# A change to a kernel

A Trainium2 kernel in Tile. Each change is traced through the code before it is run; then its result is given, and at the end why.

## The inputs

From the reference program:

~~~python
D_MODEL = 1024
BATCH = 1
SEQ = 1024
DEPTH = 1
HEAD_DIM = 64
MIX_WIDTH = D_MODEL
A_HEADS = MIX_WIDTH // (2 * HEAD_DIM)
A_KV_HEADS = max(1, A_HEADS // 4)
B_HEADS = MIX_WIDTH // HEAD_DIM - A_HEADS
A_WIDTH = A_HEADS * HEAD_DIM
A_KV_WIDTH = A_KV_HEADS * HEAD_DIM
B_WIDTH = B_HEADS * HEAD_DIM
IN_WIDTH = A_WIDTH + 2 * A_KV_WIDTH + 3 * B_WIDTH
IN_SPLITS = (A_WIDTH, A_WIDTH + A_KV_WIDTH, A_WIDTH + 2 * A_KV_WIDTH,
             A_WIDTH + 2 * A_KV_WIDTH + B_WIDTH, A_WIDTH + 2 * A_KV_WIDTH + 2 * B_WIDTH)
ROPE_THETA = 10000.0
GRID_W = 64
Q_BLOCK = 128
DILATED_PATTERNS = ((128, 1), (512, 4), (2048, 16))
SUBSEQ_BLOCK = 64
N_GROUPS = 4
EXPERTS_PER_GROUP = 8
N_EXPERTS = N_GROUPS * EXPERTS_PER_GROUP
TOP_K = 2
D_EXPERT = D_MODEL // 2
MOE_BLOCK = 512
EPS = 1e-6
NEG_INF = -1e30
kernel_name = "hymba_axial_gqa_longnet_hmoe_encoder"
_drawn_inputs = setup_inputs
def setup_inputs(seed: int = 0) -> dict:
    key = jax.random.key(seed)
    ks = jax.random.split(key, 20)
    f32 = jnp.float32
    def nrm(k, shape, scale):
        return jax.random.normal(k, shape, f32) * scale
    def gain(k, shape):
        return 1.0 + 0.02 * jax.random.normal(k, shape, f32)
    return {
        "x": jax.random.normal(ks[0], (BATCH, SEQ, D_MODEL), f32),
        "norm1_g": gain(ks[1], (DEPTH, D_MODEL)),
        "w_in": nrm(ks[2], (DEPTH, D_MODEL, IN_WIDTH), D_MODEL ** -0.5),
        "q_norm_g": gain(ks[3], (DEPTH, HEAD_DIM)),
        "k_norm_g": gain(ks[4], (DEPTH, HEAD_DIM)),
        "out_norm_a_g": gain(ks[5], (DEPTH, A_WIDTH)),
        "out_norm_b_g": gain(ks[6], (DEPTH, B_WIDTH)),
        "w_out": nrm(ks[7], (DEPTH, MIX_WIDTH, D_MODEL), MIX_WIDTH ** -0.5),
        "norm2_g": gain(ks[8], (DEPTH, D_MODEL)),
        "router_group_w": nrm(ks[9], (DEPTH, D_MODEL, N_GROUPS), D_MODEL ** -0.5),
        "router_group_b": nrm(ks[10], (DEPTH, N_GROUPS), 0.01),
        "router_expert_w": nrm(ks[11], (DEPTH, D_MODEL, N_EXPERTS), D_MODEL ** -0.5),
        "router_expert_b": nrm(ks[12], (DEPTH, N_EXPERTS), 0.01),
        "w_gate": nrm(ks[13], (DEPTH, N_EXPERTS, D_MODEL, D_EXPERT), D_MODEL ** -0.5),
        "w_up": nrm(ks[14], (DEPTH, N_EXPERTS, D_MODEL, D_EXPERT), D_MODEL ** -0.5),
        "w_down": nrm(ks[15], (DEPTH, N_EXPERTS, D_EXPERT, D_MODEL), D_EXPERT ** -0.5),
        "final_norm_g": gain(ks[16], (D_MODEL,)),
    }
def setup_inputs(seed=0):
    import zlib
    import numpy as np
    out = dict(_drawn_inputs(seed))
    spreads = {}
    factors = {'q_norm_g': 2.941,
     'k_norm_g': 3.447,
     'out_norm_a_g': 3.767,
     'out_norm_b_g': 3.562,
     'norm2_g': 2.99,
     'router_group_b': 4.781,
     'router_expert_b': 5.988,
     'final_norm_g': 2.862}
    for name, (base, spread) in spreads.items():
        noise = np.random.default_rng([zlib.crc32(name.encode()), seed]).standard_normal(out[name].shape)
        drawn = base * np.exp(spread * noise) if base else spread * noise
        out[name] = __import__('jax').numpy.asarray(drawn.astype(out[name].dtype))
    for name, factor in factors.items():
        out[name] = (out[name] * factor).astype(out[name].dtype)
    return out
~~~

## The kernel

This version passes the check below. Parts that the changes do not touch are left out, as marked.

~~~python
import math
from contextlib import ExitStack
import numpy as np
import concourse.bass as bass
import concourse.tile as tile
from concourse import mybir
from concourse.bass import ds
from concourse._compat import with_exitstack
F32 = mybir.dt.float32
F32R = mybir.dt.float32r
BF = mybir.dt.bfloat16
I32 = mybir.dt.int32
U32 = mybir.dt.uint32
AF = mybir.ActivationFunctionType
OP = mybir.AluOpType
AX = mybir.AxisListType
P = 128
S = 1024
D = 1024
NT = S // P
HD = 64
NE = 32
FE = 512
EPS = 1e-6
NEG = -1e30
FAR = 1 << 20
RATE = 2.4
RATE_O = 1.5
RA = 3
RC = 17
KR = 5
PAT = (1, 0, 1, 1, 1, 1, 1, 0)
RB = 6
MAXC = 1024
def _window(j):
    return min(max(128 * j - 64, 0), S - 256)
def _tables():
    p = np.arange(P)
    tok = 128 * np.arange(NT)[None, :] + p[:, None]
    def inv_freq(dim):
        e = np.arange(0, dim, 2, dtype=np.float32) / np.float32(dim)
        return np.float32(1.0) / np.power(10000.0, e.astype(np.float64)).astype(np.float32)
    def rot(ang):
        c, s = np.cos(ang.astype(np.float64)), np.sin(ang.astype(np.float64))
        return np.concatenate([c, c, -s, s], -1).astype(np.float32)
    fa, fb = inv_freq(32), inv_freq(64)
    row, col = (tok // 64).astype(np.float32), (tok % 64).astype(np.float32)
    tab_a = rot(np.concatenate([row[..., None] * fa, col[..., None] * fa], -1))
    tab_b = rot(tok.astype(np.float32)[..., None] * fb)
    def add(mult):
        return np.where(mult == 2, 8 * math.log(2.0), np.where(mult == 1, 0.0, NEG)).astype(np.float32)
    q = np.arange(256)
    cls = []
    for t in range(2):
        k = 128 * t + p
        near = np.abs(k[:, None] - q[None, :]) <= 64
        same = (k[:, None] - q[None, :]) % 4 == 0
        cls.append(add(near.astype(int) + same))
    band = []
    for j in (0, 1, 1, 7):
        near = np.abs((128 * j + p)[:, None] - (_window(j) + q)[None, :]) <= 64
        band.append(add(near.astype(int)))
    masks = np.stack(cls + band, 1)
    eye = np.eye(P, dtype=np.float32)
    tri = (p[:, None] < p[None, :]).astype(np.float32)
    small = np.zeros((P, 64), np.float32)
    small[:, 0:32] = np.arange(32)
    small[:, 32] = 128.0 * (1 + p // 32)
    small[:, 33] = 128.0 * (5 + p // 32)
    small[:, 34] = p % 32
    small[:, 35] = p
    small[:, 36:60] = -0.5
    small[:, 60:64] = p[:, None] // 32 == np.arange(4)
    slots = np.broadcast_to(np.arange(P, dtype=np.float32), (P, P))
    mats = np.concatenate([eye, tri, small, slots], 1)
    back = (p[None, None, :] == 4 * (p % 32)[:, None, None] + np.arange(4)[None, :, None]).astype(np.float32)
    return {"tab_a": tab_a, "tab_b": tab_b, "masks": masks.astype(np.float32), "mats": mats, "back": back}
def _dram(t, offset, ap):
    return bass.AP(tensor=t.tensor, offset=t.offset + offset, ap=ap)
def _all(t, n, offset=0):
    return _dram(t, offset, [[0, P], [1, n]])
def _tokens(t, j):
    return t[0, P * j:P * j + P]
@with_exitstack
def tile_encoder(ctx, tc, I, out, dbg=None):
    nc = tc.nc
    V, A, G, T = nc.vector, nc.scalar, nc.gpsimd, nc.tensor
    def act(o, i, f=AF.Copy, **kw):
        A.activation(o, i, f, **kw)
    def rstd(o, ss, n):
        G.tensor_scalar(o, ss, 1.0 / n, EPS, op0=OP.mult, op1=OP.add)
        return G.tensor_tensor(o, o, small[:, 36:36 + o.shape[1]], op=OP.pow).ins
    def split(hi, lo, src, eng=None):
        act(hi, src)
        (eng or V).tensor_tensor(lo, src, hi, op=OP.subtract)
    def dump(name, ap, b=None):
        if dbg is not None and name in dbg:
            d = dbg[name]
            nc.sync.dma_start(d if b is None else d[:, 512 * b:512 * b + 512], ap)
    const = ctx.enter_context(tc.tile_pool(name="const", bufs=1))
    dram = ctx.enter_context(tc.tile_pool(name="dram", bufs=1, space=bass.MemoryType.DRAM))
    psum = {}
    def banks_for(stack, **bufs):
        psum.clear()
        pool = stack.enter_context(tc.tile_pool(name="psum", bufs=1, space=bass.MemoryType.PSUM))
        for tag, n in bufs.items():
            psum[tag] = (pool, n)
    def bank(tag, shape, dt=F32, name=None):
        pool, n = psum[tag]
        return pool.tile(shape, dt, tag=tag, name=name or f"ps_{tag}", bufs=n)
    mats = const.tile([P, 448], F32, name="mats")
    A.dma_start(mats, I["mats"])
    eye, tri, small, slots = mats[:, 0:128], mats[:, 128:256], mats[:, 256:320], mats[:, 320:448]
    eyer = const.tile([P, P], F32R, name="eyer")
    V.tensor_copy(eyer, eye)
    trib = const.tile([P, P], BF, name="trib")
    V.tensor_copy(trib, tri)
    oneb = const.tile([P, P], BF, name="oneb")
    V.memset(oneb, 1.0)
    bq_d = dram.tile([8, P, NT, 3 * HD], F32, name="bq_d")
    bk_d = dram.tile([8, P, NT, 2 * HD], F32, name="bk_d")
    bv_d = dram.tile([S, 512], F32, name="bv_d")
    xn_d = dram.tile([S, D], F32, name="xn_d")
    y_d = dram.tile([S, D], F32, name="y_d")
    slot_d = [dram.tile([MAXC * NE, 2], I32, name=f"slot_d{i}") for i in range(4)]
    more_d = dram.tile([256, 4], I32, name="more_d")
    count = const.tile([1, 1], I32, name="count")
    proj = ctx.enter_context(tc.tile_pool(name="proj", bufs=1))
    q_a = proj.tile([P, NT, 512], F32, name="q_a")
# ... lines 130 to 133 left out
    inp = inx.enter_context(tc.tile_pool(name="inp", bufs=1, side="right"))
    inp2 = inx.enter_context(tc.tile_pool(name="inp2", bufs=3, side="right"))
    u_hi = [inp.tile([P, 8, P], F32R, name=f"uh{j}") for j in range(NT)]
    u_lo = [inp.tile([P, 8, P], F32R, name=f"ul{j}") for j in range(NT)]
    tab_b = inp.tile([P, NT, 128], F32, name="tab_b")
    tab_q = inp.tile([P, NT, 128], F32, name="tab_q")
    kst = att.enter_context(tc.tile_pool(name="kst", bufs=2))
# ... lines 141 to 144 left out
    def load_chunk(n):
        w_raw[n] = []
        for kk in range(4):
            raw = inp2.tile([P, 2, 256], F32, name="raw", bufs=5)
            nc.sync.dma_start(raw, _dram(I["w_in"], kk * 256 * 2304 + chunks[n][2],
                                         [[2304, P], [P * 2304, 2], [1, 256]]))
            w_raw[n].append(raw)
    def split_chunk(n):
        w_in[n] = []
        for kk in range(4):
            wh = inp2.tile([P, 2, 256], F32R, name="wih", bufs=6)
            wl = inp2.tile([P, 2, 256], F32R, name="wil", bufs=6)
            split(wh, wl, w_raw[n][kk])
            w_in[n].append((wh, wl))
    def rotary(q, tab, tmp):
        heads = q.shape[2]
        t = tmp.rearrange("p (j h a d) -> p j h a d", j=2, a=2, d=32)[:, :, :heads]
        for j in range(2):
            qv = q[:, j].rearrange("p h (a d) -> p h a d", a=2)
            for a in range(2):
                s = tab[:, j, None, 64 + 32 * a:96 + 32 * a].to_broadcast([P, heads, 32])
                V.tensor_tensor(t[:, j, :, a], qv[:, :, 1 - a], s, op=OP.mult)
        for j in range(2):
            c = tab[:, j, None, 0:64].to_broadcast([P, heads, HD])
            V.tensor_tensor(q[:, j], q[:, j], c, op=OP.mult)
            V.tensor_tensor(q[:, j], q[:, j], t[:, j].rearrange("p h a d -> p h (a d)"), op=OP.add)
    def norm_rotary(q, tab):
        heads = q.shape[2]
        tmp = inp2.tile([P, 512], F32, name="rot", bufs=1)
        t = tmp.rearrange("p (j h d) -> p j h d", j=2, d=HD)[:, :, :heads]
        r = inp2.tile([P, 2, 8], F32, name="rq")
        rv = r.rearrange("p n (j h) -> p n j h", j=2)[:, :, :, :heads]
        for j in range(2):
            G.tensor_tensor(t[:, j], q[:, j], q[:, j], op=OP.mult)
            V.tensor_reduce(rv[:, 0, j], t[:, j], axis=AX.X, op=OP.add)
            rstd(rv[:, 1, j], rv[:, 0, j], HD)
        rotary(q, tab, tmp)
        for j in range(2):
            V.tensor_tensor(q[:, j], q[:, j], rv[:, 1, j, :, None].to_broadcast([P, heads, HD]), op=OP.mult)
    def job(n, jp):
        ps = bank("ip", [P, 2, 256])
        for k in range(8):
# ... lines 187 to 192 left out
            yield
        what, c0, _ = chunks[n]
        js = slice(2 * jp, 2 * jp + 2)
        if what == "kv":
            act(kv_a[:, js], ps)
            norm_rotary(kv_a[:, js, 0:128].rearrange("p j (h d) -> p j h d", d=HD), tab_k[:, js])
        elif what == "qa":
            act(q_a[:, js, c0:c0 + 256], ps)
            norm_rotary(q_a[:, js, c0:c0 + 256].rearrange("p j (h d) -> p j h d", d=HD), tab_q[:, js])
        else:
            t = inp2.tile([P, 2, 256], F32, name="stage", bufs=2)
            act(t, ps)
            if what < 2:
                tmp = inp2.tile([P, 512], F32, name="rot", bufs=1)
                rotary(t.rearrange("p j (h d) -> p j h d", d=HD), tab_b[:, js], tmp)
            if what == 2:
                nc.sync.dma_start(bv_d[256 * jp:256 * jp + 256, c0:c0 + 256].rearrange("(j p) c -> p j c", p=P), t)
            else:
                th = inp2.tile([P, 2, 256], F32R, name="sth", bufs=1)
                tl = t.bitcast(F32R)
                split(th, tl, t)
                for part, src in enumerate((th, th, tl) if what == 0 else (tl, th)):
                    to = (bq_d, bk_d)[what][c0 // 64:c0 // 64 + 4, :, js, HD * part:HD * part + HD]
                    for jj in range(2):
                        nc.sync.dma_start(to[:, :, jj].rearrange("h p d -> p h d"),
                                          src[:, jj].bitcast(F32).rearrange("p (h d) -> p h d", d=HD))
        yield
    def run(g):
        for _ in g:
            pass
    def flipped(dst, src, rows):
        for b in range(2):
            ps = bank("x", [P, 4, P], F32R)
            for i in range(4):
                T.transpose(ps[:rows, i], src[:, 4 * b + i], eyer)
            act(dst[:rows, 512 * b:512 * b + 512].rearrange("p (j i) -> p j i", j=4), ps[:rows])
            yield
    def keys(src, kst, tmp):
        st = tmp.tile([P, NT, 2, HD], F32R, name="k_st", bufs=1)
        split(st[:, :, 0], st[:, :, 1], src)
        k2 = kst.tile([P, S], F32R, name="k2")
        k1 = kst.tile([66, S], F32R, name="k1")
        with tc.issue_after(rows_x[NT - 1][2]):
            G.memset(k1[64:66].bitcast(F32), 1.0)
        yield from flipped(k2, st.rearrange("p j a d -> p j (a d)"), P)
        act(k1[0:64], k2[0:64])
        yield
        return k2, k1
    def queries(src, qst):
        qh = qst.tile([P, NT, 2, HD], F32R, name="q_st", bufs=1)
        ql = qst.tile([P, NT, 66], F32R, name="ql_st")
        act(qh, src[:, :, None, :].to_broadcast([P, NT, 2, HD]))
        V.tensor_tensor(ql[:, :, 0:64], src, qh[:, :, 0], op=OP.subtract)
        q2 = qst.tile([P, S], F32R, name="q2")
        yield from flipped(q2, qh.rearrange("p j a d -> p j (a d)"), P)
        return q2, ql
    def shifts(ql, m, qst):
        t = qst.tile([P, NT], F32, name="negm")
        V.tensor_scalar(t, m, -1.0, None, op0=OP.mult)
        V.tensor_copy(ql[:, :, 64], t)
        V.tensor_tensor(ql[:, :, 65], t, ql[:, :, 64], op=OP.subtract)
        q1 = qst.tile([66, S], F32R, name="q1")
        yield from flipped(q1, ql, 66)
        return q1
    first = ExitStack()
    f1 = first.enter_context(tc.tile_pool(name="f1", bufs=1))
    f2 = first.enter_context(tc.tile_pool(name="f2", bufs=2))
    tab_k = f1.tile([P, NT, 128], F32, name="tab_k")
    kv_a = f1.tile([P, NT, 256], F32, name="kv_a")
    g1 = f1.tile([P, D], F32, name="g1")
    rows_x = {}
    def first_sums(j):
        x = f2.tile([P, D], F32, name="x", bufs=3)
        nc.sync.dma_start(x, _tokens(I["x"], j))
        ss = f2.tile([P, 2], F32, name="ss", bufs=3)
        junk = f2.tile([P, D], BF, name="junk", bufs=1)
        act(junk, x, AF.Square, accum_out=ss[:, 0:1])
        rows_x[j] = x, ss, rstd(ss[:, 1:2], ss[:, 0:1], D)
# ... lines 271 to 275 left out
    gq = f1.tile([P, 4, HD], F32, name="gq")
# ... lines 277 to 279 left out
    for j in range(NT):
# ... lines 281 to 285 left out
        u = f2.tile([P, D], F32, name="u")
# ... lines 287 to 292 left out
        if j == 1:
            split_chunk(0)
            with tc.issue_after(rows_x[2][2]):
                for n in range(2):
                    for a in range(2):
                        G.tensor_copy(gq[:, 2 * n + 1, 32 * a:32 * a + 32], gq[:, 2 * n, 32 - 32 * a:64 - 32 * a])
                G.tensor_tensor(tab_k, tab_q, gb[:, 1][:, None, :].to_broadcast([P, NT, 128]), op=OP.mult)
                G.tensor_tensor(tab_q, tab_q, gb[:, 0][:, None, :].to_broadcast([P, NT, 128]), op=OP.mult)
        if j % 2:
            run(job(0, j // 2))
    load_chunk(1)
    split_chunk(1)
    init = f1.tile([P, NE * MAXC // P, 2], I32, name="init")
    with tc.issue_after(rows_x[NT - 1][2]):
        G.memset(init, 0)
        G.iota(init[:, :, 0], pattern=[[1, NE * MAXC // P]], base=FAR, channel_multiplier=NE * MAXC // P)
        for t in slot_d:
            G.dma_start(t.rearrange("(p i) f -> p i f", p=P), init)
    kv = {}
    def prepare_keys():
        for g in range(2):
            k2, k1 = yield from keys(kv_a[:, :, 64 * g:64 * g + 64], kst, f1)
            v = kst.tile([P, NT, P], F32R, name="v_st")
            split(v[:, :, 0:64], v[:, :, 64:128], kv_a[:, :, 128 + 64 * g:192 + 64 * g])
            kv[g] = k2, k1, v
            yield
# ... lines 319 to 324 left out
    dump("kv_a", kv_a)
    first.close()
    def rest_of_projection():
        for n in range(2, 9):
            if n not in w_raw:
                load_chunk(n)
            split_chunk(n)
            if n + 1 < 9:
                load_chunk(n + 1)
            for jp in range(4):
                yield from job(n, jp)
    turn = [0]
    def weights(p, s, pp, share):
        ph = pp.tile([P, 512], F32R, name="ph", bufs=3)
        pl = pp.tile([P, 512], F32R, name="pl", bufs=3)
        act(p, s, AF.Exp, scale=0.125)
        act(ph, p)
        turn[0] += share
        e = V
        if turn[0] >= 1:
            e, turn[0] = G, turn[0] - 1
        e.tensor_tensor(pl, p, ph, op=OP.subtract)
        return ph, pl
    def attend(n, stages, steps, ahead, pace):
        state, at = {}, {}
        def stage(k, h):
            state[h] = yield from stages[k](h, state.get(h))
        def advance(g, times):
            for _ in range(times):
                if next(g, g) is g:
                    return False
            return True
# ... lines 357 to 378 left out
    qst = att.enter_context(tc.tile_pool(name="qst", bufs=2))
    pp = att.enter_context(tc.tile_pool(name="pp", bufs=2))
    onef = const.tile([P, 2], F32, name="onef")
    V.memset(onef, 1.0)
    eye2 = const.tile([P, HD], F32, name="eye2")
    V.tensor_tensor(eye2, eye[:, 0:64], eye[:, 64:128], op=OP.add)
    def prepare_a(h, _):
        k2, k1, v = kv[h // 4]
        q2, ql = yield from queries(q_a[:, :, 64 * h:64 * h + 64], qst)
        m2 = qst.tile([P, NT, 2], F32, name="m2")
# ... lines 389 to 394 left out
        m = qst.tile([P, NT], F32, name="m")
# ... lines 396 to 398 left out
    def steps_a(h, state):
# ... lines 400 to 402 left out
        for b in range(2):
            qs = slice(512 * b, 512 * b + 512)
            st = {}
            def front(kt, qs=qs, st=st):
# ... lines 407 to 410 left out
                p = pp.tile([P, 512], F32, name="p", bufs=3)
# ... lines 412 to 414 left out
                elif kt == 1:
                    st["s"] = pp.tile([P, 512], F32, name="psum")
                    G.tensor_tensor(st["s"], st["p"], p, op=OP.add)
                else:
                    G.tensor_tensor(st["s"], st["s"], p, op=OP.add)
            def back(kt, b=b, st=st):
                if kt == 0:
# ... lines 422 to 426 left out
                if kt == NT - 1:
                    o = pp.tile([P, 512], F32, name="o")
# ... lines 429 to 433 left out
                    r = pp.tile([P, 4], F32, name="rden")
                    V.reciprocal(r, ps[:, :, 64])
                    V.tensor_tensor(q_a[:, 4 * b:4 * b + 4, 64 * h:64 * h + 64], ps[:, :, 0:64],
                                    r[:, :, None].to_broadcast([P, 4, HD]), op=OP.mult)
            todo += [(lambda kt=kt, f=front: f(kt), lambda kt=kt, f=back: f(kt)) for kt in range(NT)]
        return todo
# ... lines 440 to 442 left out
    while side is not None:
        next(turns, None)
        due += RATE
        while due >= 1:
            due -= 1
            if next(side, side) is side:
                side = None
                break
    inx.close()
    obp = ctx.enter_context(tc.tile_pool(name="obp", bufs=1, side="right"))
    o_b = [obp.tile([P, 2, 512], F32, name=f"o_b{i}") for i in range(4)]
    attb = ExitStack()
    kst2 = attb.enter_context(tc.tile_pool(name="kst2", bufs=3, side="right"))
    qst2 = attb.enter_context(tc.tile_pool(name="qst2", bufs=2, side="right"))
    pp2 = attb.enter_context(tc.tile_pool(name="pp2", bufs=2, side="right"))
    mcon = attb.enter_context(tc.tile_pool(name="mcon", bufs=1, side="right"))
    masks = mcon.tile([P, 6, 256], F32, name="masks")
    A.dma_start(masks, I["masks"])
    mask_c, mask_w = masks[:, 0:2], masks[:, 2:6]
    back_m = mcon.tile([P, 4, P], F32, name="back")
    A.dma_start(back_m, I["back"])
    own = small[:, 60:64]
    groups = {0: (0, 0, 448), 1: (3, 320, 512), 2: (6, 704, 320)}
    k_st = [mcon.tile([P, NT, 2 * HD], F32R, name=f"k_st{i}") for i in range(2)]
    q_st = [mcon.tile([P, NT, 3 * HD + 2], F32R, name=f"q_st{i}") for i in range(2)]
    k1s = [mcon.tile([66, S], F32R, name=f"k1_{i}") for i in range(2)]
    v_ws = [mcon.tile([P, NT, 65], F32, name=f"v_w{i}") for i in range(2)]
    v_cs = [mcon.tile([P, 4, 2, 65], F32, name=f"v_c{i}") for i in range(2)]
# ... lines 471 to 476 left out
    def prepare_b(h, _):
# ... lines 478 to 482 left out
        k2 = kst2.tile([P, S], F32R, name="k2")
        yield from flipped(k2, k, P)
        q2 = qst2.tile([P, S], F32R, name="q2", bufs=3)
        yield from flipped(q2, q[:, :, 0:128], P)
        mc = qst2.tile([P, 4, 2], F32, name="mc", bufs=3)
        junk = qst2.tile([P, 256], F32, name="junk", bufs=1)
        for c in range(4):
# ... lines 490 to 492 left out
            for t in range(2):
                V.tensor_tensor_reduce(junk, ps[:, t], mask_c[:, t], 1.0, NEG, op0=OP.add, op1=OP.max,
                                       accum_out=mc[:, c, t:t + 1])
            yield
        return k2, q2, mc
    def finish_b(h, state):
# ... lines 499 to 503 left out
        mw = qst2.tile([P, NT], F32, name="mw")
        junk = qst2.tile([P, 256], F32, name="junk", bufs=1)
        mx = qst2.tile([P, 4, 4, 2], F32, name="mx")
        V.tensor_tensor(mx, mc[:, :, None, :].to_broadcast([P, 4, 4, 2]),
                        own[:, None, :, None].to_broadcast([P, 4, 4, 2]), op=OP.mult)
        pm = bank("x", [P, 4, 2])
        for c in range(4):
            T.matmul(pm, back_m[:, c], mx[:, c], start=(c == 0), stop=(c == 3))
        m = qst2.tile([P, NT], F32, name="m")
        V.tensor_copy(m.rearrange("p (t i) -> p t i", t=2), pm.rearrange("p i t -> p t i"))
        yield
        for j0 in range(0, NT, 2):
# ... lines 516 to 519 left out
            for t in range(2):
                w = 0 if j0 + t == 0 else 3 if j0 + t == NT - 1 else 1
                V.tensor_tensor_reduce(junk, ps[:, t], mask_w[:, w], 1.0, NEG, op0=OP.add, op1=OP.max,
                                       accum_out=mw[:, j0 + t:j0 + t + 1])
            yield
# ... lines 525 to 528 left out
        t = qst2.tile([P, NT], F32, name="negm")
        V.tensor_tensor(m, m, mw, op=OP.max)
        V.tensor_scalar(t, m, -1.0, None, op0=OP.mult)
        V.tensor_copy(q[:, :, 192], t)
        V.tensor_tensor(q[:, :, 193], t, q[:, :, 192], op=OP.subtract)
        q1 = qst2.tile([66, S], F32R, name="q1")
        yield from flipped(q1, q[:, :, 128:194], 66)
        return k2, k1, q2, q1, v_w, v_c
    def steps_b(h, state):
        k2, k1, q2, q1, v_w, v_c = state
        st = {}
        def masked(ps, mask):
            p = pp2.tile([P, 512], F32, name="p", bufs=3)
            V.tensor_tensor(p, ps.rearrange("p a b -> p (a b)"), mask.rearrange("p a b -> p (a b)"), op=OP.add)
            act(p, p, AF.Exp, scale=0.125)
            return p
        def front_c(c):
            ps = bank("b", [P, 2, 256])
            for t in range(2):
                ks = slice(512 * t + c, 512 * t + 512, 4)
                T.matmul(ps[:, t], k2[:, ks], q2[:, c::4], start=True, stop=False)
                T.matmul(ps[:, t], k1[:, ks], q1[:, c::4], start=False, stop=True)
            st["c", c] = masked(ps, mask_c)
        def back_c(c):
            if c == 0:
                st["o"] = pp2.tile([65, S], F32, name="ob", bufs=2)
            if c % 2 == 0:
                st["po"] = bank("ip", [P, 2, 256])
            po, cc = st["po"], c % 2
            p = st["c", c]
            for t in range(2):
                T.matmul(po[0:65, cc], v_c[:, c, t], p[:, 256 * t:256 * t + 256], start=(cc == 0 and t == 0),
                         stop=(t == 1), skip_group_check=True)
            if cc:
                act(st["o"].rearrange("p (i c) -> p c i", c=4)[:, c - 1:c + 1], po[0:65])
        def front_w(j0):
            ps = bank("b", [P, 2, 256])
            for t in range(2):
                j, w0 = j0 + t, _window(j0 + t)
                T.matmul(ps[:, t], k2[:, P * j:P * j + P], q2[:, w0:w0 + 256], start=True, stop=False)
                T.matmul(ps[:, t], k1[:, P * j:P * j + P], q1[:, w0:w0 + 256], start=False, stop=True)
            w = 0 if j0 == 0 else 2 if j0 == NT - 2 else 1
            st["w", j0] = masked(ps, mask_w[:, w:w + 2])
        def back_w(j0):
            p = st["w", j0]
            o = st["o"]
            for t in range(2):
# ... lines 576 to 583 left out
                if end:
                    V.tensor_tensor(o[:, b0:b0 + nb], o[:, b0:b0 + nb], po[0:65, 0:nb], op=OP.add)
            if j0 == NT - 2:
                for b in range(2):
# ... lines 588 to 590 left out
                    r = pp2.tile([P, 4], F32, name="rden")
                    V.reciprocal(r, ps[:, :, 64])
                    for i in range(2):
                        V.tensor_tensor(o_b[2 * b + i][:, :, 64 * h:64 * h + 64], ps[:, 2 * i:2 * i + 2, 0:64],
                                        r[:, 2 * i:2 * i + 2, None].to_broadcast([P, 2, HD]), op=OP.mult)
        return [(lambda c=c: front_c(c), lambda c=c: back_c(c)) for c in range(4)] + \
            [(lambda j=j: front_w(j), lambda j=j: back_w(j)) for j in range(0, NT, 2)]
# ... lines 598 to 600 left out
    dump("o_a", q_a)
    att.close()
    outb = ctx.enter_context(tc.tile_pool(name="outb", bufs=1))
    h_b = outb.tile([P, NT, 512], F32, name="h_b")
    raw_a = ctx.enter_context(tc.tile_pool(name="raw_a", bufs=RA))
    wo = ExitStack()
    wop = wo.enter_context(tc.tile_pool(name="wo", bufs=4))
    wk = wo.enter_context(tc.tile_pool(name="wk", bufs=2))
    w_out, raws = [], {}
    g_o = wk.tile([P, D], F32, name="g_o", bufs=1)
    def load_out(k):
        raws[k] = raw_a.tile([P, D], F32, name="raw")
        nc.sync.dma_start(raws[k], I["w_out"][0, P * k:P * k + P])
    def split_out(k):
        wh = wop.tile([P, D], F32R, name="woh")
        wl = wop.tile([P, D], F32R, name="wol")
        split(wh, wl, raws[k])
        w_out.append((wh, wl))
    def turned(o, i, tag):
        on = wk.tile([P, 512], F32, name="on")
        ss = wk.tile([P, 2], F32, name="ss2")
# ... lines 622 to 624 left out
        o_hi = wk.tile([P, 4, P], F32R, name="o_hi")
        o_lo = wk.tile([P, 4, P], F32R, name="o_lo")
# ... lines 627 to 631 left out
    def half_product(i, o, ps, b):
        for k in range(4):
            wh, wl = w_out[4 * i + k]
            for n, (lhs, rhs) in enumerate(((o[0], wh), (o[0], wl), (o[1], wh))):
                T.matmul(ps, lhs[:, k], rhs[:, 512 * b:512 * b + 512], start=(k == 0 and n == 0),
                         stop=(k == 3 and n == 2))
            yield
    def first_half():
# ... lines 640 to 649 left out
        for j in range(NT):
            x = [wk.tile([P, 512], F32, name="x2") for _ in range(2)]
# ... lines 652 to 657 left out
            for b, h in enumerate((q_a, h_b)):
                ps = bank("d", [P, 512])
                yield from half_product(0, now, ps, b)
                V.tensor_tensor(h[:, j], ps, x[b], op=OP.add)
        for k in range(4, 8):
            split_out(k)
# ... lines 664 to 670 left out
    run(more)
    attb.close()
    mixers.close()
    nraw = [-1]
    freed = []
    for i in range(4):
        freed += [t[:, 2 * i:2 * i + 2] for t in (q_a, h_b)] + ([o_b[i]] if i else [])
    NU = RA + RC + len(freed) + RB
    def raw_unit():
        nraw[0] += 1
        n = nraw[0] % NU
        if n < RC:
            return raw_c.tile([P, D], F32, name="rawc")
        if n < RC + RA:
            return raw_a.tile([P, D], F32, name="raw")
        if n < RC + RA + 11:
            return freed[n - RC - RA].rearrange("p a f -> p (a f)")
        return raw_b.tile([P, D], F32, name="rawb")
    def load_unit(e, i):
        raw = raw_unit()
        if i < 8:
            t, to = I[("w_gate", "w_up")[i % 2]][0], raw.rearrange("p (a f) -> p a f", a=2)
            rows = slice(P * (i // 2 * 2), P * (i // 2 * 2 + 2))
        else:
            t, to, rows = I["w_down"][0], raw, slice(P * (i - 8), P * (i - 7))
        if isinstance(e, int):
            t = t[e, rows]
        else:
            t = t[ds(e, 1), rows].rearrange("o r f -> (o r) f")
        nc.sync.dma_start(to, t.rearrange("(a p) f -> p a f", p=P) if i < 8 else t)
        return raw
    order = []
# ... lines 703 to 711 left out
    def load_until(n):
        for e, i in order[len(units):n]:
            units[e, i] = load_unit(e, i)
    lst = ctx.enter_context(tc.tile_pool(name="lst", bufs=1, side="right"))
    raw_c = ctx.enter_context(tc.tile_pool(name="raw_c", bufs=RC, side="right"))
    with tc.tile_pool(name="rt", bufs=1, side="right") as rt, \
            tc.tile_pool(name="wo2", bufs=2, side="right") as wo2, ExitStack() as st:
        banks_for(st, a=2, b=3, c=1, d=1, s=1)
        g2 = rt.tile([P, D], F32, name="g2")
        A.dma_start(g2, _all(I["norm2_g"], D))
        wr = rt.tile([P, 8, 36], F32, name="wr")
        A.dma_start(wr[:, :, 0:4], I["router_group_w"][0].rearrange("(k p) n -> p k n", p=P))
        A.dma_start(wr[:, :, 4:36], I["router_expert_w"][0].rearrange("(k p) n -> p k n", p=P))
        gk = rt.tile([P, 8], F32, name="gk")
        A.dma_start(gk, I["norm2_g"][0].rearrange("(k p) -> p k", p=P))
        G.tensor_tensor(wr, wr, gk[:, :, None].to_broadcast([P, 8, 36]), op=OP.mult)
        br = rt.tile([P, 36], F32, name="br")
        A.dma_start(br[:, 0:4], _all(I["router_group_b"], 4))
        A.dma_start(br[:, 4:36], _all(I["router_expert_b"], 32))
        cum = rt.tile([P, NE], BF, name="cum")
        V.memset(cum, 0.0)
        iota = small[:, 0:32]
        tiles = {}
        def mixed(j):
            tiles[j] = turned(o_b[j // 2][:, j % 2], 1, "a")
        def projected(j):
            o = tiles[j]
            ss = wo2.tile([P, 8], F32, name="ss3")
            h = (q_a[:, j], h_b[:, j])
            xn = wo2.tile([P, D], F32, name="xn")
            for b in range(2):
                bs = slice(512 * b, 512 * b + 512)
                ps = bank("b", [P, 512])
                run(half_product(1, o, ps, b))
                V.tensor_tensor(h[b], ps, h[b], op=OP.add)
                act(xn[:, bs], h[b], AF.Square, accum_out=ss[:, 4 + b:5 + b])
            V.tensor_tensor(ss[:, 6:7], ss[:, 4:5], ss[:, 5:6], op=OP.add)
            rstd(ss[:, 7:8], ss[:, 6:7], D)
            for b in range(2):
                bs = slice(512 * b, 512 * b + 512)
                V.scalar_tensor_tensor(xn[:, bs], h[b], ss[:, 7:8], g2[:, bs], op0=OP.mult, op1=OP.mult)
            nc.sync.dma_start(xn_d[P * j:P * j + P], xn)
            for b in range(2):
                nc.sync.dma_start(y_d[P * j:P * j + P, 512 * b:512 * b + 512], h[b])
            tiles[j] = h, ss
        def routed(j):
            h, ss = tiles[j]
            xt = wo2.tile([P, 8, P], F32, name="xt", bufs=1)
            for b in range(2):
                ps = bank("a", [P, 4, P])
                for k in range(4):
                    T.transpose(ps[:, k], h[b][:, k * P:k * P + P], eye)
                act(xt[:, 4 * b:4 * b + 4], ps)
            ps = bank("c", [P, 36])
            for k in range(8):
                T.matmul(ps, xt[:, k], wr[:, k], start=(k == 0), stop=(k == 7))
            lg = wo2.tile([P, 4 + 4 + 32], F32, name="lg")
            V.memset(lg[:, 4:8], NEG)
            for a, b in ((0, 4), (4, 36)):
                V.scalar_tensor_tensor(lg[:, 2 * a:b + a], ps[:, a:b], ss[:, 7:8], br[:, a:b], op0=OP.mult, op1=OP.add)
            top = wo2.tile([P, 8], F32, name="top")
            at = wo2.tile([P, 8], U32, name="at")
            V.max(top, lg[:, 0:8])
            V.max_index(at, top, lg[:, 0:8])
            r = wo2.tile([P, 16], F32, name="r")
            e4 = wo2.tile([P, 8], F32, name="e4")
            V.tensor_scalar(r[:, 0:1], top[:, 0:1], -1.0, None, op0=OP.mult)
            act(e4[:, 0:4], lg[:, 0:4], AF.Exp, bias=r[:, 0:1], accum_out=r[:, 1:2])
            V.tensor_copy(r[:, 3:4], at[:, 0:1])
            V.tensor_scalar(e4[:, 4:8], iota[:, 0:4], r[:, 3:4], 1.0, op0=OP.is_equal, op1=OP.subtract)
            V.tensor_scalar(e4[:, 4:8], e4[:, 4:8], -NEG, None, op0=OP.mult)
            le = wo2.tile([P, 4, 8], F32, name="le")
            V.tensor_tensor(le, lg[:, 8:40].rearrange("p (g e) -> p g e", g=4),
                            e4[:, 4:8, None].to_broadcast([P, 4, 8]), op=OP.add)
            le = le.rearrange("p g e -> p (g e)")
            top2 = wo2.tile([P, 8], F32, name="top2")
            at2 = wo2.tile([P, 8], U32, name="at2")
            V.max(top2, le)
            V.max_index(at2, top2, le)
            V.tensor_copy(r[:, 4:6], at2[:, 0:2])
            oh = wo2.tile([P, 2, NE], F32, name="oh")
            for k in range(2):
                V.tensor_scalar(oh[:, k], iota, r[:, 4 + k:5 + k], None, op0=OP.is_equal)
            ob = wo2.tile([P, NE], BF, name="ohb")
            V.tensor_tensor(ob, oh[:, 0], oh[:, 1], op=OP.add)
            pc = bank("d", [P, NE])
            T.matmul(pc, trib, ob, start=True, stop=False)
            T.matmul(pc, oneb, cum, start=False, stop=True)
            V.tensor_tensor(cum, cum, ob, op=OP.add)
            V.reciprocal(r[:, 2:3], r[:, 1:2])
            V.tensor_tensor(r[:, 7:8], top2[:, 1:2], top2[:, 0:1], op=OP.subtract)
            act(r[:, 6:7], r[:, 7:8], AF.Exp)
            V.tensor_scalar(r[:, 7:8], r[:, 6:7], 1.0, None, op0=OP.add)
            V.reciprocal(r[:, 7:8], r[:, 7:8])
            V.tensor_tensor(r[:, 8:9], r[:, 7:8], r[:, 2:3], op=OP.mult)
            V.tensor_tensor(r[:, 9:10], r[:, 8:9], r[:, 6:7], op=OP.mult)
            V.tensor_scalar(r[:, 10:11], small[:, 35:36], -1.0, float(S - P * j), op0=OP.mult, op1=OP.add)
            for k in range(2):
                tmp = wo2.tile([P, NE], F32, name="tmp")
                V.scalar_tensor_tensor(tmp, pc, 1.0, oh[:, k], op0=OP.mult, op1=OP.mult,
                                       accum_out=r[:, 12 + k:13 + k])
                put = wo2.tile([P, P], F32, name="put")
                V.tensor_scalar(put, slots, r[:, 12 + k:13 + k], None, op0=OP.is_equal)
                what = wo2.tile([P, 2, NE], F32, name="what")
                for n, col in enumerate((10, 8 + k)):
                    V.tensor_scalar(what[:, n], oh[:, k], r[:, col:col + 1], None, op0=OP.mult)
                T.matmul(first_at, put, what.rearrange("p a b -> p (a b)"), start=(j == 0 and k == 0),
                         stop=(j == NT - 1 and k == 1), skip_group_check=True)
            ent = lst.tile([P, 2, 2], I32, name="ent", bufs=NT)
            idx = lst.tile([P, 2], I32, name="idx", bufs=NT)
            V.tensor_scalar(ent[:, :, 0], small[:, 35:36].to_broadcast([P, 2]), float(P * j), None, op0=OP.add)
            V.tensor_copy(ent.bitcast(F32)[:, :, 1], r[:, 8:10])
            V.scalar_tensor_tensor(idx, r[:, 12:14], float(NE), r[:, 4:6], op0=OP.mult, op1=OP.add)
            tiles[j] = ent, idx
            dump(f"r{j}", r[:, 0:10])
            for b in range(2):
                dump(f"h{j}", h[b], b)
            dump(f"idx{j}", idx)
        def listed(j):
            ent, idx = tiles[j]
            for k in range(2):
                G.indirect_dma_start(out=slot_d[2 * (j % 2) + k][:, :],
                                     out_offset=bass.IndirectOffsetOnAxis(ap=idx[:, k:k + 1], axis=0),
                                     in_=ent[:, k], in_offset=None)
        load_until(RC)
        first_at = bank("s", [P, 2 * NE])
        mixed(0)
        for j in range(NT):
            if j + 1 < NT:
                mixed(j + 1)
            projected(j)
            if j + 1 == NT:
                wo.close()
                raw_b = ctx.enter_context(tc.tile_pool(name="raw_b", bufs=RB))
            if j:
                routed(j - 1)
                listed(j - 1)
            if j and j % 2 == 0:
                load_until(RC + RA + 3 * j // 2 - 1)
        x_g = o_b[0].rearrange("p a f -> p (a f)")
        G.memset(x_g, 0.0)
        routed(NT - 1)
        load_until(NU)
        rows = lst.tile([P, NE], I32, name="rows")
        gate = lst.tile([P, NE], F32, name="gate")
        V.tensor_scalar(rows, first_at[:, 0:NE], -1.0, float(S), op0=OP.mult, op1=OP.add)
        V.tensor_copy(gate, first_at[:, NE:2 * NE])
        cum4 = lst.tile([P, 4, NE], BF, name="cum4")
        V.tensor_copy(cum4, cum[:, None, :].to_broadcast([P, 4, NE]))
    moe = ExitStack()
    banks_for(moe, a=2, b=2, c=2, d=2)
    ex = moe.enter_context(tc.tile_pool(name="ex", bufs=2))
    wpart = moe.enter_context(tc.tile_pool(name="wpart", bufs=3))
    def list_blocks():
        pn = bank("a", [P, 8])
        T.matmul(pn[:, 0:1], cum4.rearrange("p a b -> p (a b)"), oneb[:, 0:1], start=True, stop=True)
        full = lst.tile([P, 2], F32, name="full")
        fullb = lst.tile([P, 2], BF, name="fullb")
        n1 = lst.tile([P, 1], F32, name="n1")
        V.tensor_copy(n1, pn[:, 0:1])
        V.tensor_tensor(full, n1.to_broadcast([P, 2]), small[:, 32:34], op=OP.is_gt)
        V.tensor_copy(fullb, full)
        pn = bank("a", [P, 8])
        T.matmul(pn[:, 0:2], trib, fullb, start=True, stop=False, skip_group_check=True)
        T.matmul(pn[:, 1:2], oneb, fullb[:, 0:1], start=False, stop=False, skip_group_check=True)
        T.matmul(pn[:, 2:3], oneb, fullb[:, 0:1], start=False, stop=False, skip_group_check=True)
        T.matmul(pn[:, 2:3], oneb, fullb[:, 1:2], start=False, stop=True, skip_group_check=True)
        V.tensor_copy(count, pn[0:1, 2:3])
        mrow = lst.tile([P, 2], F32, name="mrow")
        far = lst.tile([P, 1], F32, name="far")
        V.tensor_scalar(far, small[:, 35:36], float(FAR), None, op0=OP.add)
        V.scalar_tensor_tensor(mrow, full, 0.0, far.to_broadcast([P, 2]), op0=OP.is_equal, op1=OP.mult)
        mi = lst.tile([P, 2], I32, name="mi")
        V.tensor_tensor(mi, mrow, pn[:, 0:2], op=OP.add)
        ment = lst.tile([P, 2, 4], I32, name="ment")
        V.memset(ment, 0)
        for b in range(2):
            V.tensor_copy(ment[:, b, 0:1], small[:, 32 + b:33 + b])
            V.tensor_copy(ment[:, b, 1:2], small[:, 34:35])
            G.indirect_dma_start(out=more_d[:, :], out_offset=bass.IndirectOffsetOnAxis(ap=mi[:, b:b + 1], axis=0),
                                 in_=ment[:, b], in_offset=None, bounds_check=255, oob_is_err=False)
    def merged(t, n):
        rows = ex.tile([P, n], I32, name="rows", bufs=1)
        gate = ex.tile([P, n], F32, name="gate", bufs=1)
        V.tensor_reduce(rows, t.rearrange("p t n f -> p n f t")[:, :, 0], axis=AX.X, op=OP.min)
        V.tensor_reduce(gate, t.bitcast(F32).rearrange("p t n f -> p n f t")[:, :, 1], axis=AX.X, op=OP.max)
        return rows, gate
    def load_rows(rows):
        G.indirect_dma_start(out=x_g, out_offset=None, in_=xn_d[:, :],
                             in_offset=bass.IndirectOffsetOnAxis(ap=rows, axis=0),
                             bounds_check=S - 1, oob_is_err=False)
        return x_g
    def parts(raw):
        wh = wpart.tile([P, D], F32R, name="wh")
        wl = wpart.tile([P, D], F32R, name="wl")
        split(wh, wl, raw)
        return wh, wl
    def rows_in(xg):
        x_hi = ex.tile([P, 8, P], F32R, name="x_hi")
        x_lo = ex.tile([P, 8, P], F32R, name="x_lo")
        for b in range(2):
            ps = bank("a", [P, 4, P])
            for k in range(4):
                T.transpose(ps[:, k], xg[:, (4 * b + k) * P:(4 * b + k + 1) * P], eye)
            split(x_hi[:, 4 * b:4 * b + 4], x_lo[:, 4 * b:4 * b + 4], ps)
        return x_hi, x_lo, bank("b", [P, 512]), bank("c", [P, 512])
    def gate_up(st, u):
        x_hi, x_lo, pg, pu = st
        for n in range(8):
            wh, wl = parts(u[n])
            for i, (lhs, rhs) in enumerate(((x_hi, wh), (x_lo, wh), (x_hi, wl))):
                for a in range(2):
                    k = 2 * (n // 2) + a
                    T.matmul((pg, pu)[n % 2], lhs[:, k], rhs[:, 512 * a:512 * a + 512],
                             start=(k == 0 and i == 0), stop=(k == 7 and i == 2))
            yield
    def hidden(st):
        pg, pu = st[2:]
        sg = ex.tile([P, FE], F32, name="sg", bufs=1)
        act(sg, pg, AF.Silu)
        V.tensor_tensor(sg, sg, pu, op=OP.mult)
        return sg
    def down(sg, rows, gate, u):
        ps = bank("a", [P, 4, P])
        for k in range(4):
            T.transpose(ps[:, k], sg[:, P * k:P * k + P], eye)
        h_hi = ex.tile([P, 4, P], F32R, name="h_hi", bufs=1)
        h_lo = ex.tile([P, 4, P], F32R, name="h_lo", bufs=1)
        split(h_hi, h_lo, ps)
        yield
        py = [bank("d", [P, 512]) for _ in range(2)]
        for k in range(4):
            w = parts(u(k))
            for i, (lhs, n) in enumerate(((h_hi, 0), (h_lo, 0), (h_hi, 1))):
                for b in range(2):
                    T.matmul(py[b], lhs[:, k], w[n][:, 512 * b:512 * b + 512],
                             start=(k == 0 and i == 0), stop=(k == 3 and i == 2))
            yield
        y = ex.tile([P, D], F32, name="y", bufs=1)
        for b in range(2):
            act(y[:, 512 * b:512 * b + 512], py[b], scale=gate)
        G.indirect_dma_start(out=y_d[:, :], out_offset=bass.IndirectOffsetOnAxis(ap=rows, axis=0),
                             in_=y, in_offset=None, bounds_check=S - 1, oob_is_err=False, compute_op=OP.add)
        yield
    with tc.manual_schedule(engines={mybir.EngineType.PE}):
        before, st = iter(()), rows_in(load_rows(rows[:, 0:1]))
        listed(NT - 1)
        for e in range(NE):
            load_until(max(20 + 12 * e, NU))
            u = [units.get((e, i)) for i in range(8)]
            for n, _ in enumerate(gate_up(st, u)):
                for _ in range(PAT[n]):
                    next(before, None)
                if n == KR and e + 1 < NE:
                    coming = rows_in(load_rows(rows[:, e + 1:e + 2]))
            run(before)
            before = down(hidden(st), rows[:, e:e + 1], gate[:, e:e + 1], lambda k, e=e: units[e, 8 + k])
            st = coming
        load_until(len(order))
        run(before)
    list_blocks()
    gf = raw_c.tile([P, D], F32, name="rawc")
    nc.sync.dma_start(gf, _all(I["final_norm_g"], D))
    n = nc.values_load(count[0:1, 0:1], min_val=0, max_val=224, skip_runtime_bounds_check_because="counted")
    with tc.For_i(0, n, 1) as i:
        at = ex.tile([1, 4], I32, name="at")
        nc.sync.dma_start(at, more_d[ds(i, 1)])
        eng = (mybir.EngineType.SP, mybir.EngineType.Pool)
        first = nc.values_load(at[0:1, 0:1], engines=eng, min_val=0, max_val=MAXC - P,
                               skip_runtime_bounds_check_because="counted")
        e = nc.values_load(at[0:1, 1:2], engines=eng, min_val=0, max_val=NE - 1,
                           skip_runtime_bounds_check_because="counted")
        u = [load_unit(e, i) for i in range(12)]
        some = ex.tile([P, 4, 1, 2], I32, name="some", bufs=1)
        for i, t in enumerate(slot_d):
            G.dma_start(some[:, i], t.rearrange("(s e) f -> s e f", e=NE)[ds(first, P), ds(e, 1)])
        rows, gate = merged(some, 1)
        st = rows_in(load_rows(rows[:, 0:1]))
        run(gate_up(st, u))
        run(down(hidden(st), rows[:, 0:1], gate[:, 0:1], lambda k: u[8 + k]))
    moe.close()
    with tc.tile_pool(name="fin", bufs=4) as fin:
        for j in range(NT):
            ya = fin.tile([P, D], F32, name="ya")
            yb = fin.tile([P, D], BF, name="yb", bufs=1)
            nc.sync.dma_start(ya, y_d[P * j:P * j + P])
            ss = fin.tile([P, 2], F32, name="ss4")
            act(yb, ya, AF.Square, accum_out=ss[:, 0:1])
            rstd(ss[:, 1:2], ss[:, 0:1], D)
            V.scalar_tensor_tensor(ya, ya, ss[:, 1:2], gf, op0=OP.mult, op1=OP.mult)
            nc.sync.dma_start(_tokens(out, j), ya)
_INS = ["x", "norm1_g", "w_in", "q_norm_g", "k_norm_g", "out_norm_a_g", "out_norm_b_g", "w_out", "norm2_g",
        "router_group_w", "router_group_b", "router_expert_w", "router_expert_b", "w_gate", "w_up", "w_down",
        "final_norm_g"]
def kernel(**inputs):
    import concourse.bacc as bacc
    from concourse.bass_utils import run_bass_kernel_spmd
    nc = bacc.Bacc("TRN2", target_bir_lowering=False, num_devices=1)
    arrays = {n: np.ascontiguousarray(inputs[n]) for n in _INS}
    arrays.update(_tables())
    I = {}
    feed = {}
    for n, a in arrays.items():
        feed[f"in_{n}"] = a
        I[n] = nc.dram_tensor(f"in_{n}", a.shape, mybir.dt.from_np(a.dtype), kind="ExternalInput").ap()
    out = nc.dram_tensor("out", (1, S, D), F32, kind="ExternalOutput").ap()
    with tile.TileContext(nc, schedule_with_timeline_sim=True) as tc:
        tile_encoder(tc, I, out)
    r = run_bass_kernel_spmd(nc, [feed], core_ids=[0])
    return r.results[0]["out"]
~~~

## The check

Each version is built for the chip and then run in the instruction-level simulator with its race detector on. The run must end, and the outputs must be finite and agree with the reference within bounds. A version can fail by a data race, a semaphore race, a deadlock, NaN or inf, wrong values, a read of memory that it has not written, or a refusal by the build. The simulator fills memory that was never written with NaN and refuses most reads of bytes that still belong to an earlier tile. Tile gives a tile its slot at its first write; tiles of one tag take their slots in the order in which the code first writes them, while other ready work may be reordered; a deadlock over slots is found when the kernel is built. The race detector takes semaphore waits and drains, with what follows from them, as order. Queue order serves between TensorE's matmuls and transposes, except in the row-tile case below; on another engine it does not order a compute instruction's write after an earlier compute instruction's read, whatever the distance. It also counts as data races, when nothing orders them, two engines on one PSUM bank and 32-partition quadrant, reads included; two matmuls from different row tiles of one tiling mode into one bank and quadrant; and two Pool instructions in which different Q7 cores both read or both write the same 16 partitions, the cores being counted from each operand's start partition. A wait on an engine's compute instruction covers its earlier compute instructions. Most reads of SBUF or PSUM bytes last written under another tensor's name are refused, padding included.

## Change 1, to the kernel above

~~~diff
--- before.py
+++ after.py
@@ -25,6 +25,7 @@
 NEG = -1e30
 FAR = 1 << 20
 RATE = 2.4
+JV = 6
 RATE_O = 1.5
 RA = 3
 RC = 17
@@ -756,7 +757,7 @@
             tiles[j] = h, ss
         def routed(j):
             h, ss = tiles[j]
-            xt = wo2.tile([P, 8, P], F32, name="xt", bufs=1)
+            xt = wo2.tile([P, 8, P], F32, name="xt")
             for b in range(2):
                 ps = bank("a", [P, 4, P])
                 for k in range(4):
@@ -778,8 +779,7 @@
             V.tensor_scalar(r[:, 0:1], top[:, 0:1], -1.0, None, op0=OP.mult)
             act(e4[:, 0:4], lg[:, 0:4], AF.Exp, bias=r[:, 0:1], accum_out=r[:, 1:2])
             V.tensor_copy(r[:, 3:4], at[:, 0:1])
-            V.tensor_scalar(e4[:, 4:8], iota[:, 0:4], r[:, 3:4], 1.0, op0=OP.is_equal, op1=OP.subtract)
-            V.tensor_scalar(e4[:, 4:8], e4[:, 4:8], -NEG, None, op0=OP.mult)
+            V.tensor_scalar(e4[:, 4:8], iota[:, 0:4], r[:, 3:4], NEG, op0=OP.not_equal, op1=OP.mult)
             le = wo2.tile([P, 4, 8], F32, name="le")
             V.tensor_tensor(le, lg[:, 8:40].rearrange("p (g e) -> p g e", g=4),
                             e4[:, 4:8, None].to_broadcast([P, 4, 8]), op=OP.add)
@@ -811,16 +811,16 @@
                 V.scalar_tensor_tensor(tmp, pc, 1.0, oh[:, k], op0=OP.mult, op1=OP.mult,
                                        accum_out=r[:, 12 + k:13 + k])
                 put = wo2.tile([P, P], F32, name="put")
-                V.tensor_scalar(put, slots, r[:, 12 + k:13 + k], None, op0=OP.is_equal)
+                (V if j >= JV else G).tensor_scalar(put, slots, r[:, 12 + k:13 + k], None, op0=OP.is_equal)
                 what = wo2.tile([P, 2, NE], F32, name="what")
                 for n, col in enumerate((10, 8 + k)):
-                    V.tensor_scalar(what[:, n], oh[:, k], r[:, col:col + 1], None, op0=OP.mult)
+                    (V if j >= JV else G).tensor_scalar(what[:, n], oh[:, k], r[:, col:col + 1], None, op0=OP.mult)
                 T.matmul(first_at, put, what.rearrange("p a b -> p (a b)"), start=(j == 0 and k == 0),
                          stop=(j == NT - 1 and k == 1), skip_group_check=True)
             ent = lst.tile([P, 2, 2], I32, name="ent", bufs=NT)
             idx = lst.tile([P, 2], I32, name="idx", bufs=NT)
-            V.tensor_scalar(ent[:, :, 0], small[:, 35:36].to_broadcast([P, 2]), float(P * j), None, op0=OP.add)
-            V.tensor_copy(ent.bitcast(F32)[:, :, 1], r[:, 8:10])
+            G.tensor_scalar(ent[:, :, 0], small[:, 35:36].to_broadcast([P, 2]), float(P * j), None, op0=OP.add)
+            G.tensor_copy(ent.bitcast(F32)[:, :, 1], r[:, 8:10])
             V.scalar_tensor_tensor(idx, r[:, 12:14], float(NE), r[:, 4:6], op0=OP.mult, op1=OP.add)
             tiles[j] = ent, idx
             dump(f"r{j}", r[:, 0:10])
@@ -845,7 +845,6 @@
                 raw_b = ctx.enter_context(tc.tile_pool(name="raw_b", bufs=RB))
             if j:
                 routed(j - 1)
-                listed(j - 1)
             if j and j % 2 == 0:
                 load_until(RC + RA + 3 * j // 2 - 1)
         x_g = o_b[0].rearrange("p a f -> p (a f)")
@@ -955,7 +954,6 @@
         yield
     with tc.manual_schedule(engines={mybir.EngineType.PE}):
         before, st = iter(()), rows_in(load_rows(rows[:, 0:1]))
-        listed(NT - 1)
         for e in range(NE):
             load_until(max(20 + 12 * e, NU))
             u = [units.get((e, i)) for i in range(8)]
@@ -965,11 +963,14 @@
                 if n == KR and e + 1 < NE:
                     coming = rows_in(load_rows(rows[:, e + 1:e + 2]))
             run(before)
+            if e < NT:
+                listed(e)
+            if e == NT:
+                list_blocks()
             before = down(hidden(st), rows[:, e:e + 1], gate[:, e:e + 1], lambda k, e=e: units[e, 8 + k])
             st = coming
         load_until(len(order))
         run(before)
-    list_blocks()
     gf = raw_c.tile([P, D], F32, name="rawc")
     nc.sync.dma_start(gf, _all(I["final_norm_g"], D))
     n = nc.values_load(count[0:1, 0:1], min_val=0, max_val=224, skip_runtime_bounds_check_because="counted")
@@ -990,7 +991,7 @@
         run(gate_up(st, u))
         run(down(hidden(st), rows[:, 0:1], gate[:, 0:1], lambda k: u[8 + k]))
     moe.close()
-    with tc.tile_pool(name="fin", bufs=4) as fin:
+    with tc.tile_pool(name="fin", bufs=8) as fin:
         for j in range(NT):
             ya = fin.tile([P, D], F32, name="ya")
             yb = fin.tile([P, D], BF, name="yb", bufs=1)
~~~

### Trace

1. Hunks in order.
 - `JV = 6`: new constant.
 - `xt`: loses `bufs=1`, so it takes the `wo2` default of 2 slots.
 - `e4[:, 4:8]`: two Vector ops become one (`not_equal`, then `mult` by NEG).
 - `put` and `what`: move to Pool for j < 6.
 - `ent`: both writes move to Pool.
 - `listed(j - 1)` and `listed(NT - 1)`: removed, replaced by `listed(e)` for e < 8.
 - `list_blocks()`: moved into the expert loop at e = 8, with two bank "a" tiles.
 - `fin`: 4 slots to 8.

2. `JV` is a module constant that exists before `routed` reads it. Nothing else carries that name in the printed lines.

3. Does the second `xt` slot fit? `xt` is `[P, 8, P]` F32, which is 8·128·4 = 4096 bytes per partition, so `wo2` grows by 4096. The pools open together with `wo2`, before `wo.close()`, need adding up. All sums are in bytes, without padding, from printed tiles only.
 - const: mats 1792, eyer 512, trib 256, oneb 256, count 4, onef 8, eye2 256. Sum 3084.
 - proj `q_a`: 8·512·4 = 16384.
 - `h_b`: 16384.
 - `raw_a`: RA = 3 slots of 4096 = 12288.
 - `wop`: woh and wol, 4 slots each of 4096 = 32768.
 - `wk`: g_o 4096; on, o_hi, o_lo and x2 at 2·2048 each = 16384; ss2 16. Sum 20496.
 - Left total: 101404.

4. Right side at the same time.
 - `obp`: four tiles of 2·512·4 = 16384.
 - `raw_c`: 17·4096 = 69632.
 - `lst`: ent 8·16, idx 8·8, rows 128, gate 128, cum4 256, and 68 for full, fullb, n1, mrow, far, mi and ment. Sum 772 (full 8, fullb 4, n1 4, mrow 8, far 4, mi 8, ment 32).
 - `rt`: 4096 + 1152 + 32 + 144 + 64 = 5488.
 - `wo2`, two slots each: ss3 64, xn 8192, lg 320, top 64, at 64, r 128, e4 64, le 256, top2 64, at2 64, oh 512, ohb 128, tmp 256, put 1024, what 512. Sum 11712.
 - `xt`: 4096 before, 8192 after.
 - Right total: 108084 before, 112180 after.

5. Together the two sides are 209488 before and 213584 after. The Trainium skill's SBUF page gives 224 KiB active, less 16 KiB of descriptor scratch, about 208 KiB usable, which is 212992. Before, the sum leaves 3504 bytes, so the passing kernel fits. After, it is 592 bytes over, and padding or tiles in the left-out lines can only add.

6. Are all those pools really open together? `wo.close()` comes at `j + 1 == NT`, after `projected(7)`. `routed(0)` to `routed(5)` run before that, with `xt` rotating through both slots. `mixed(j)` writes `on`, `o_hi` and `o_lo`, and `half_product(1, ...)` reads `w_out[4..7]`, so `wop` and `wk` are live. `obp`, `outb`, `raw_a` and `raw_c` sit on `ctx`, and `o_b` is read by `mixed`. The earlier pools (`att`, `inx`, `attb`) are closed and were not counted. No printed line shrinks the sum.

7. Is 212992 the right order for the limit? A cross-check is the MoE phase: const 3084, q_a and h_b 32768, raw_a 12288, raw_b 24576, wpart 24576, obp 16384, lst 772, raw_c 69632. `ex` adds x_hi and x_lo 16384, sg 2048, h_hi and h_lo 4096, y 4096 and small tiles. That is about 210.7 thousand bytes, also just below 212992. The sizing RC = 17, RB = 6 is thus consistent with that limit, and the explicit `bufs=1` on `xt` fits the same tightness. The overrun stays open as a real failure, with the margin of a few hundred bytes as the doubt.

8. `e4`: iota differing from the group index gives 1·NEG, equality gives 0·NEG = -0. The old pair gave (0 - 1)·1e30 = -1e30 or 0. Both add identically into `le`.

9. Pool ops: `put` reads `slots` and `r`, `what` reads `oh` and `r`, all SBUF. `tmp`, which reads the PSUM `pc`, stays on Vector. All start at partition 0, so each core keeps its own 16 partitions. Reuse of two-slot `put` and `what` after the PE read is a dependency Tile tracks and guards with a semaphore. `ent` gets an int32 output of p + 128j, exact in fp32, and its second column through the F32 bitcast of the same tile. Every element is written before `listed`.

10. `listed(e)`: `ent` and `idx` have `bufs=NT` and 8 allocations each, so `tiles[0..7]` stay live. `routed(7)` precedes the expert loop, so all eight pairs exist by name. Trips 0, 3 and 7 write `slot_d[0..1]`, `[2..3]`, `[2..3]`. Tile tracks writes to the same DRAM tile, and the `For_i` read comes after.

11. `list_blocks` at e = 8: 8 < 32, so it runs once. `run(before)` has finished `down(7)`, and the x transposes of `coming` have their split readers already coded. First `pn` takes a bank "a" slot, is read into `n1`, and the second `pn` waits on `fullb`. PE in code order waits only on Vector and ScalarE work whose inputs precede it, so no cycle appears. `cum4` was written before `moe`. `count` is read by `values_load` afterwards.

12. `fin` at 8 slots takes 32768 + 2048 plus 64, after `moe.close()` released over 50000 bytes of `ex` and `wpart`. It fits.

13. Ranking: the moved work on Pool and PE closes in steps 8 to 11. What stands is step 5: the extra 4096 bytes of `xt` take the printed tiles past 208 KiB while `wop`, `wk` and `raw_c` are live. That would be met when the build allocates the pools. The forecast is a refusal for lack of space, with the narrow excess as the main uncertainty.

Verdict before the run: the build refuses it (chance of passing: 30 in 100).

### Result

The version was refused by the build.

~~~text
ValueError: Not enough space for pool "wo2" with 19.4375 kb per partition, max_allocated=0 in MemoryType.SB. There was 18.125 kb per partition left
  Pool allocated at kernel.py:719
  line 1020, in kernel: tile_encoder(tc, I, out)
~~~

## Trying a fix

Step 5 found it: the 8192 bytes of `xt` bring `wo2` to 19904 bytes, the message's 19.4375 kb, against 18.125 left. A repair must free 1344 bytes; three half-size `xt` slots free 2048 and still let consecutive calls overlap.

~~~diff
--- before.py
+++ after.py
@@ -758,13 +758,14 @@
         def routed(j):
             h, ss = tiles[j]
-            xt = wo2.tile([P, 8, P], F32, name="xt")
+            xt = []
             for b in range(2):
                 ps = bank("a", [P, 4, P])
                 for k in range(4):
                     T.transpose(ps[:, k], h[b][:, k * P:k * P + P], eye)
-                act(xt[:, 4 * b:4 * b + 4], ps)
+                xt.append(wo2.tile([P, 4, P], F32, name="xt", bufs=3))
+                act(xt[b], ps)
             ps = bank("c", [P, 36])
             for k in range(8):
-                T.matmul(ps, xt[:, k], wr[:, k], start=(k == 0), stop=(k == 7))
+                T.matmul(ps, xt[k // 4][:, k % 4], wr[:, k], start=(k == 0), stop=(k == 7))
             lg = wo2.tile([P, 4 + 4 + 32], F32, name="lg")
             V.memset(lg[:, 4:8], NEG)
~~~

`wo2` becomes 11712 + 3·2048 = 17856 bytes, or 17.4375 kb, inside 18.125. Each call of `routed` holds two halves, and a third slot serves the next call; a reused slot waits only on matmuls of an earlier call, so no cycle arises. The remaining risk is a fault that the refusal hid, in the Pool comparisons or in `list_blocks` within the expert loop; both read as sound. Chance of passing: 80 in 100.

The patched version passed the check.

The run confirms that `wo2` fits with three half-size `xt` slots, and that the rest of change 1 passes with them; no hunk was tested alone, and nothing was run on a chip. The patch cures the fault for the check. It gives up a fourth half: the second half of one `routed` call waits for matmuls of the call before on its first half.

## Why change 1 failed

A pool must fit in the space left per partition when it is opened, as the refusal shows. `xt` without its own `bufs` takes the default of `wo2`, which is 2. What protected these lines was `bufs=1`: it held `wo2` to 15808 bytes, 2752 under the space left, while `wop`, `wk`, `obp` and the 17 slots of `raw_c` were open.

On a chip. The build refuses this version, so no program exists and nothing reaches a chip.

The trace in hindsight. The forecast was right, and steps 3 to 5 decided it.

Step 5's margins, "leaves 3504 bytes" and "592 bytes over", were given as bounds from printed tiles only. The message puts them at 2752 and 1344, so 752 bytes came from padding, left-out lines or the assumed limit; which of them is not shown. The result settles the doubt about the narrow overrun.

The refusal left the later changes on Pool, in `listed`, `list_blocks` and `fin` untested. The patched version ran them and passed, in line with steps 8 to 12, though none was tested alone.

To carry over. When a change gives a tile more or larger slots, as by dropping an explicit `bufs=1` so that the pool's default applies, multiply the slot's bytes by the number of slots, add the pool's other tiles, padding and every pool open together with it, those opened later included, at the point where that sum is largest, and compare the sum with the space per partition, because a kernel sized close to the limit may lack room for even one more slot.
